# A change to a kernel

A Trainium2 kernel in raw Bass. Each change is traced through the code before it is run; then its result is given, and at the end why.

## The inputs

From the reference program:

~~~python
D_MODEL = 1024
BATCH = 1
SEQ = 128
DEPTH = 1
DEC_BATCH = 1
DEC_SEQ = 512
PAST_LEN = 128
GRID_W = 64
GLA_HEADS = 4
GLA_DK = D_MODEL // 16
GLA_DV = D_MODEL // 8
GLA_WIDTH = GLA_HEADS * GLA_DV
GATE_RANK = 16
GATE_NORM = 16.0
CHUNK = 64
POOL_WINDOWS = (2, 4, 8, 16)
POOL_GROUPS = 4
POOL_WIDTH = D_MODEL // 2
POOL_GC = POOL_WIDTH // POOL_GROUPS
MIX_WIDTH = GLA_WIDTH + POOL_WIDTH
N_EXPERTS = 16
CAPACITY_FACTOR = 2
D_FF_EXPERT = ((8 * D_MODEL // 3 + 127) // 128) * 128
SPLITS = (GLA_HEADS * GLA_DK, GLA_HEADS * GLA_DK, GLA_WIDTH, GLA_WIDTH, GATE_RANK, GATE_RANK, POOL_WIDTH)
IN_COLS = sum(SPLITS)
EPS = 1e-6
kernel_name = "hybrid_gla_pool_ecmoe_diffusion_step"
_drawn_inputs = setup_inputs
def setup_inputs(seed: int = 0) -> dict:
    key = jax.random.key(seed)
    ks = jax.random.split(key, 24)
    f32 = jnp.float32
    D = D_MODEL
    nrm = lambda k, shape, s: jax.random.normal(k, shape, f32) * s
    st_shape = (DEC_BATCH, DEPTH, GLA_HEADS, GLA_DK, GLA_DV)
    return {
        "x_prompt": nrm(ks[0], (BATCH, SEQ, D), 1.0),
        "x_sample": nrm(ks[1], (DEC_BATCH, DEC_SEQ, D), 1.0),
        "state_gla_fwd": nrm(ks[2], st_shape, 1.0),
        "state_gla_bwd": nrm(ks[3], st_shape, 1.0),
        "c": nrm(ks[4], (DEC_BATCH, D), 1.0),
        "c_ctx": nrm(ks[5], (D,), 1.0),
        "norm_mix_g": 1.0 + nrm(ks[6], (DEPTH, D), 0.02),
        "w_ada": nrm(ks[7], (DEPTH, D, 6 * D), 0.5 * D ** -0.5),
        "b_ada": nrm(ks[8], (DEPTH, 6 * D), 0.02),
        "w_in": nrm(ks[9], (DEPTH, D, IN_COLS), D ** -0.5),
        "w_a_up_f": nrm(ks[10], (DEPTH, GATE_RANK, GLA_HEADS * GLA_DK), GATE_RANK ** -0.5),
        "b_a_f": nrm(ks[11], (DEPTH, GLA_HEADS * GLA_DK), 0.1),
        "w_a_up_b": nrm(ks[12], (DEPTH, GATE_RANK, GLA_HEADS * GLA_DK), GATE_RANK ** -0.5),
        "b_a_b": nrm(ks[13], (DEPTH, GLA_HEADS * GLA_DK), 0.1),
        "gla_norm_g": 1.0 + nrm(ks[14], (DEPTH, GLA_DV), 0.02),
        "w_pool": nrm(ks[15], (DEPTH, POOL_GROUPS, POOL_GC, POOL_GC), POOL_GC ** -0.5),
        "pool_scale": 1.0 + nrm(ks[16], (DEPTH, POOL_WIDTH), 0.1),
        "w_out": nrm(ks[17], (DEPTH, MIX_WIDTH, D), MIX_WIDTH ** -0.5),
        "norm_ffn_g": 1.0 + nrm(ks[18], (DEPTH, D), 0.02),
        "w_router": nrm(ks[19], (DEPTH, D, N_EXPERTS), D ** -0.5),
        "w_e_gate": nrm(ks[20], (DEPTH, N_EXPERTS, D, D_FF_EXPERT), D ** -0.5),
        "w_e_up": nrm(ks[21], (DEPTH, N_EXPERTS, D, D_FF_EXPERT), D ** -0.5),
        "w_e_down": nrm(ks[22], (DEPTH, N_EXPERTS, D_FF_EXPERT, D), D_FF_EXPERT ** -0.5),
        "final_norm_g": 1.0 + nrm(ks[23], (D,), 0.02),
    }
def setup_inputs(seed=0):
    import zlib
    import numpy as np
    out = dict(_drawn_inputs(seed))
    spreads = {}
    factors = {'state_gla_fwd': 8.0,
     'state_gla_bwd': 8.0,
     'gla_norm_g': 8.0,
     'norm_ffn_g': 8.0,
     'final_norm_g': 2.905}
    for name, (base, spread) in spreads.items():
        noise = np.random.default_rng([zlib.crc32(name.encode()), seed]).standard_normal(out[name].shape)
        drawn = base * np.exp(spread * noise) if base else spread * noise
        out[name] = __import__('jax').numpy.asarray(drawn.astype(out[name].dtype))
    for name, factor in factors.items():
        out[name] = (out[name] * factor).astype(out[name].dtype)
    return out
~~~

## The kernel

This version passes the check below. Parts that the changes do not touch are left out, as marked.

~~~python
from contextlib import ExitStack
import concourse.bass as bass
from concourse import mybir
F32 = mybir.dt.float32
F32R = mybir.dt.float32r
U32 = mybir.dt.uint32
ALU = mybir.AluOpType
ACT = mybir.ActivationFunctionType
AX_X = mybir.AxisListType.X
P = 128
D = 1024
KD = D // P
# ... lines 13 to 17 left out
HEADS, DK, DV, CHUNK = 4, 64, 128, 64
HP = HEADS // 2
# ... lines 20 to 22 left out
EXPERTS = 16
# ... lines 24 to 39 left out
ADA_BLOCKS = 6 * D // 512
ADA_ORDER = (0, 2, 1, 3)
PRE = [("ada", b, kh) for b in ADA_ORDER[2:] for kh in range(2)]
# ... lines 43 to 46 left out
ADA_SPLIT = ADA_BLOCKS - 2
PRE += [("ada", b, kh) for b in range(ADA_FIRST, ADA_BLOCKS) for kh in range(2)]
WOUT0 = len(PRE)
PRE += [("wout", b, kh) for b in range(2) for kh in range(2)]
NPRE = len(PRE)
LAST_GATE = ADA0 + 2 * (ADA_SPLIT - ADA_FIRST)
LOADS = [*range(LAST_GATE), *range(WOUT0, NPRE - 1), *range(LAST_GATE, WOUT0), NPRE - 1]
# ... lines 54 to 63 left out
def pre_slot(n):
    if n < FRONT:
        return FRONT_SLOTS[n]
    if ADA0 + PRE_RING <= n < WOUT0:
        return SPLIT_SLOTS[LATE_PLACES[n - ADA0 - PRE_RING]]
    return (n - (FRONT if n < WOUT0 else WOUT0 - (ADA0 - FRONT))) % PRE_RING
# ... lines 70 to 75 left out
def split_count(n):
    return n - WIN0 if n < ADA0 else WIN_UNITS + n - WOUT0 + 1
def pre_split(n):
    if n < ADA0:
        return (split_count(n) - 1) % SPLIT
    return n - WOUT0
# ... lines 82 to 101 left out
def build(nc, x_prompt, x_sample, state_fwd, state_bwd, c, c_ctx, norm_mix_g, w_ada, b_ada, w_in,
# ... lines 103 to 106 left out
    with ctx:
# ... lines 108 to 134 left out
        wrt = keep("wrt", [P, KD, EXPERTS])
        vecT = keep("vecT", [P, V_ROWS])
        cond = keep("cond", [P, KD, 32])
        parts_of = keep("parts_of", [P, 2])
        modT = keep("modT", [P, 48, 2])
        modP = keep("modP", [P, 4, 2])
        scaleA = keep("scaleA", [P, KD, 2])
        scaleF = modT[:, 32:40, :]
# ... lines 143 to 150 left out
        wza = keep("wza", [P, KD, 2 * RANK])
# ... lines 152 to 155 left out
        wza_both = at("wza_both", [P, KD, SLOTS], F32R, late + 2 * KB)
        wza_hi = at("wza_hi", [P, KD, SLOTS], F32R, late + 2 * KB + KD * SLOTS * 4)
# ... lines 158 to 164 left out
        S = at("S", [P, 24, HP, DV], F32, ST)
# ... lines 166 to 175 left out
        hT = at("hT", [P, KD, NTOK], F32, DR + 20 * KB)
        proj = at("proj", [P, TILES, 4, 512], F32, DR)
        mix = at("mix", [P, TILES, 2, KD, P], F32R, DR)
        hT_split = at("hT_split", [P, 2, 2, KD // 2, NTOK], F32R, HT)
        qdec = at("qdec", [P, TILES, 4, P], F32, HT)
        attn = at("attn", [P, TILES, HEADS, P], F32, HT + 10 * KB)
# ... lines 182 to 186 left out
        on = at("on", [P, TILES, HEADS, P], F32, HT + 20 * KB)
# ... lines 188 to 192 left out
        xT = at("xT", [P, KD, P], F32, HT + 20 * KB)
        w_hix = at("w_hix", [P, UNIT], F32R, HT + 24 * KB)
        w_lox = at("w_lox", [P, UNIT], F32R, HT + 32 * KB)
        wrtS = at("wrtS", [P, 2, KD, EXPERTS], F32, wza_at)
# ... lines 197 to 235 left out
        psum = ctx.enter_context(nc.psum_tensor("bank", [P, 8, 512], F32))
        bank = [psum[:, n, :] for n in range(8)]
# ... lines 238 to 249 left out
        def ada_bank(b):
            if b < ADA_FIRST:
                return bank[5 + place_of(b) % 2]
            if b >= ADA_SPLIT:
                return bank[3 if b == ADA_SPLIT else 0]
# ... lines 255 to 257 left out
        def mix_at(m):
            return (m + HEADS) % KD
# ... lines 260 to 284 left out
        mod_row, mod_ps, mod_done, gate_ps, gate_out, gate_in, gatef_sb = map(sem, ("mod_row", "mod_ps", "mod_done", "gate_ps", "gate_out", "gate_in", "gatef_sb"))
# ... lines 286 to 291 left out
        scan_done, o_ps, o_sq, o_rt, o_n = map(sem, ("scan_done", "o_ps", "o_sq", "o_rt", "o_n"))
        p_ps, p_sb, m_ps, m_hi, m_lo = map(sem, ("p_ps", "p_sb", "m_ps", "m_hi", "m_lo"))
        wo_ps, wo_ev, x2_sq, x2_rt, x2_n = map(sem, ("wo_ps", "wo_ev", "x2_sq", "x2_rt", "x2_n"))
        xt_ps, xt_act, xt_dve, lg_ps, wrt_set, brow_ps, brow_set = map(sem, (
            "xt_ps", "xt_act", "xt_dve", "lg_ps", "wrt_set", "brow_ps", "brow_set"))
# ... lines 297 to 335 left out
        def mix_scale(m):
            return vecT[:, V_GGLA:V_GGLA + 1] if m < HEADS else vecT[:, V_PSC + m - HEADS:V_PSC + m - HEADS + 1]
        POOL_MIX, POOL_CTX = ((4, 5), (6, 2), (7, 7), (5, 1)), 4
        HEAD_MIX, HEAD_CTX = ((0, 5), (1, 3), (2, 4), (3, 7)), 2
        block = ctx.enter_context(nc.Block())
        @block.sync
        def _(sp):
            def load(dst, src, done):
                sp.dma_start(dst, src).then_inc(done, 16)
            for row, v, n in ((V_C, c[0], KD), (V_CCTX, c_ctx, KD), (V_BADA, b_ada[0], 48), (V_GMIX, norm_mix_g[0], KD)):
# ... lines 346 to 350 left out
            for n in LOADS:
# ... lines 352 to 370 left out
                if n == FRONT - 1:
                    load(wza[:, :, :], rows(w_in[0, :, 1536:1568]), small_in)
                    load(wpool[:, :, :], w_pool[0].rearrange("g c d -> c g d"), small_in)
                    load(wrt[:, :, :], rows(w_router[0]), small_in)
# ... lines 375 to 411 left out
        def _(pool):
# ... lines 413 to 425 left out
            hw = HEADS * DK
# ... lines 427 to 432 left out
            pool.wait_ge(mod_done, ADA_FIRST + 1)
# ... lines 434 to 449 left out
            for a in range(3):
                for st in range(2):
                    pool.dma_start(rows_dram[a, st].rearrange("(k p) -> k p", p=P), mrows[2 * KD * a + st:2 * KD * a + 2 * KD:2, :]).then_inc(gate_out, 16)
# ... lines 453 to 455 left out
            pool.wait_ge(o_ps, TILES)
# ... lines 457 to 460 left out
            pool.wait_ge(m_ps, HEADS + 1)
# ... lines 462 to 528 left out
        def _(act):
# ... lines 530 to 537 left out
            def high(u):
                act.wait_ge(raw_full[pre_slot(u)], 16 * (pre_loads(pre_slot(u), u) + 1))
                if pre_split(u) < SPLIT:
                    if slot_user(u) is not None:
                        act.wait_ge(unit_used, split_count(slot_user(u)))
                    else:
                        act.wait_ge(ada_used, 4)
                        act.wait_ge(x_pos, T_LAT)
                hi = w_hi[:, pre_split(u), :] if pre_split(u) < SPLIT else w_hix[:, :]
                nc.scalar.copy(hi, raw[:, pre_slot(u), :]).then_inc(hi_done, 1)
            act.dma_start(const[:, 0:P], consts[:, 0:P]).then_inc(id_in, 16)
            for row, v, k in ((V_GFFN, norm_ffn_g[0], KD), (V_GGLA, gla_norm_g[0], 1), (V_PSC, pool_scale[0], 4)):
# ... lines 550 to 586 left out
            square(4)
            turned(2)
            act.wait_ge(w0_in, 16)
            nc.scalar.copy(w0_hi[:, :], raw[:, W0_SLOT, :]).then_inc(w0_h, 1)
            mod_rows(2)
            turned(3)
            turned(4)
            for k in range(4):
                high_row(k)
            act.wait_ge(small_in, 48)
            nc.scalar.copy(wza_hi[:, :, 0:2 * RANK], wza[:, :, :]).then_inc(wza_h, 1)
            nc.scalar.copy(wza_both[:, :, 0:2 * RANK], wza[:, :, :]).then_inc(wza_h, 1)
            mod_rows(1)
            high(WIN0 + 1)
            mod_rows(3)
            for k in range(4, KD):
                high_row(k)
                if k == 5:
                    high(WIN0 + 2)
            for b in range(4):
                if b == 1:
                    act.wait_ge(xs_out, 16)
                    for t in range(TILES):
                        act.wait_ge(la_ps, t + 1)
                        nc.scalar.activation(lt[:, t, :], bank[5 + t % 2][:, :], ACT.Abs).then_inc(la_abs, 1)
                        act.wait_ge(la_abs, t + 1)
                        nc.scalar.activation(lt[:, t, :], lt[:, t, :], ACT.Exp, scale=-1.0).then_inc(la_exp, 1)
                if b < 3:
                    high(WIN0 + 2 * b + 3)
                if b == 1:
                    for t in range(TILES):
                        act.wait_ge(la_exp, t + 1)
                        nc.scalar.activation(lt[:, t, :], lt[:, t, :], ACT.Ln, bias=1.0).then_inc(la_ln, 1)
                for t in range(TILES) if b == 3 else range(0, TILES, 2):
                    if t < TILES - 1:
                        act.wait_ge(win_ps, (TILES - 1) * b + t + 1)
                    else:
                        act.wait_ge(unit_used, split_count(WIN0 + 2 * b + 1))
                    nc.scalar.activation(proj[:, t, b, :], bank[t][:, :], ACT.Silu if b == 3 else ACT.Copy).then_inc(evac_act, 1)
                if b < 2:
                    high(WIN0 + 2 * b + 4)
            def gla_exp(t):
                act.wait_ge(g_s1, t + 1)
                if t >= 2:
                    act.wait_ge(g_mask, t - 1)
                bT = bank[0][:, :].rearrange("p (c t) -> p c t", c=4)
                nc.scalar.activation(eb[:, t % 2], bT, ACT.Exp, scale=1.0 / 16).then_inc(g_exp, 1)
                nc.scalar.activation(enb[:, t % 2], bT, ACT.Exp, scale=-1.0 / 16).then_inc(g_exp, 1)
            gla_exp(0)
            for t in range(TILES):
                if t + 1 < TILES:
                    gla_exp(t + 1)
                act.wait_ge(g_kstT, t + 1)
                if t >= 2:
                    act.wait_ge(g_kv, 2 * (t - 1))
                nc.scalar.copy(kst[:, t % 2], bank[6][:, :].rearrange("p (c t) -> p c t", c=4)).then_inc(g_kcopy, 1)
                mod_rows(ADA_FIRST + t)
                if t == 0:
                    act.wait_ge(xs_out, 16)
                    act.wait_ge(la_done, TILES)
                for ch in range(2):
                    act.wait_ge(g_kv, 2 * t + ch + 1)
                    kv = bank[7 - ch][:, :].rearrange("p (a h v) -> p a h v", a=2, h=HP)
                    for direction in range(2):
                        slot = state_slot(t, ch, direction, False)
                        nc.scalar.copy(S[:, slot], kv[:, direction]).then_inc(g_kvs, 1)
                if t == TILES - 1:
                    mod_rows(9)
                    high(WOUT0)
# ... lines 656 to 673 stand in the diff
                        act.wait_ge(o_sq, t * HEADS + h + 1)
                cols = slice(tiles[0] * HEADS, tiles[-1] * HEADS + HEADS)
                nc.scalar.activation(rstd[:, cols], ss[:, cols], ACT.Sqrt, bias=eps[:, :], scale=1.0 / DV).then_inc(o_rt, 1)
            mix_high(POOL_MIX, POOL_CTX, 0)
            act.wait_ge(mod_ps, ADA_BLOCKS - 1)
# ... lines 679 to 691 stand in the diff
                act.wait_ge(x2_sq, t + 1)
                nc.scalar.activation(rstd[:, t:t + 1], ss[:, t:t + 1], ACT.Sqrt, bias=eps[:, :], scale=1.0 / D).then_inc(x2_rt, 1)
            def turned_row(t, q):
                act.wait_ge(xt_ps, 2 * t + q + 1)
                if t >= 1:
                    act.wait_ge(lg_ps, t)
                nc.scalar.copy(xT[:, 4 * q:4 * q + 4, :], bank[4 + q][:, :].rearrange("p (k n) -> p k n", k=4)).then_inc(xt_act, 1)
            def exps(t):
                act.wait_ge(r_sub, t + 1)
                nc.scalar.activation(pr[:, t, :], pr[:, t, :], ACT.Exp, accum_out=prs[:, t:t + 1]).then_inc(r_exp, 1)
            square_row(0)
            for t in range(1, T_LAT):
                turned_row(t - 1, 0)
                square_row(t)
            for t in range(T_LAT - 1):
                exps(t)
            turned_row(T_LAT - 1, 0)
            exps(T_LAT - 1)
            nc.scalar.activation(rstd[:, TILES:TILES + 1], eps[:, :], ACT.Sqrt).then_inc(primed, 1)
            square_row(T_LAT)
            act.wait_ge(x2_rc, 1)
            nc.scalar.activation(xn2[:, T_LAT, :], x2[:, T_LAT, :], ACT.Copy, scale=rstd[:, T_LAT:TILES]).then_inc(x2_n, 1)
            turned_row(T_LAT, 0)
            turned_row(T_LAT, 1)
            exps(T_LAT)
            def silu(k, i):
                if k < len(HALVES) - 1:
                    act.wait_ge(gate_half, 5 * i + k + 1)
                else:
                    act.wait_ge(unit_used, unit(CH - 1, i) + 1)
                act.wait_ge(hT_done, 6 * i + k + 1)
                nc.scalar.activation(sg[:, k, :], bank[GATE_BANKS[k]][:, 0:GCOLS], ACT.Silu).then_inc(silu_done, 1)
            with act.Fori(0, EXPERTS) as i:
                for k in range(len(HALVES)):
                    silu(k, i)
            nc.scalar.activation(rstd[:, TILES:TILES + 1], eps[:, :], ACT.Sqrt).then_inc(f_sq, 1)
            act.wait_ge(f_sq, 1)
            for t in range(TILES):
                if t < T_LAT:
                    act.wait_ge(f_add, t + 1)
                else:
                    act.wait_ge(own_ps, 2 * TILES)
                nc.scalar.activation(fjunk[:, :], acc_sb[:, t, :] if t < T_LAT else last_bank(t), ACT.Square,
                                     accum_out=ss[:, t:t + 1]).then_inc(f_sq, 1)
                act.wait_ge(f_sq, t + 2)
                nc.scalar.activation(rstd[:, t:t + 1], ss[:, t:t + 1], ACT.Sqrt, bias=eps[:, :], scale=1.0 / D).then_inc(f_rt, 1)
        @block.vector
        def _(dve):
            n = [0]
            def step(ins):
                n[0] += 1
                ins.then_inc(dve_step, 1)
                dve.wait_ge(dve_step, n[0])
            def part(ins):
                n[0] += 1
                ins.then_inc(dve_step, 1)
            def fence():
                dve.wait_ge(dve_step, n[0])
            def low(u):
                dve.wait_ge(hi_done, split_count(u))
                hi, lo = (w_hi[:, pre_split(u), :], w_lo[:, pre_split(u), :]) if pre_split(u) < SPLIT else (w_hix[:, :], w_lox[:, :])
                nc.vector.tensor_tensor(lo, raw[:, pre_slot(u), :], hi, ALU.subtract).then_inc(lo_done, 1)
            def place(t):
                dve.wait_ge(tile_in[t], 16)
                dve.wait_ge(pos_ps, t + 1)
                nc.vector.tensor_tensor(x_all[:, t, 0:512], x_all[:, t, 0:512], bank[POS_BANKS[t]][:, :], ALU.add).then_inc(x_row, 1)
                dve.wait_ge(pos_in, 32)
                nc.vector.tensor_tensor(x_all[:, t, 512:D], x_all[:, t, 512:D], pos_col[:, :], ALU.add).then_inc(x_pos, 1)
# ... lines 760 to 766 left out
            def mod_columns(b):
                at_ = place_of(b)
                dve.wait_ge(mod_ps, at_ + 1)
                if at_ >= 1:
                    dve.wait_ge(mod_done, at_ + (b >= ADA_FIRST))
# ... lines 772 to 774 left out
                nc.vector.tensor_tensor(modT[:, 4 * b:4 * b + 4, :], modP[:, :, 0:2], bias, ALU.add).then_inc(mod_done, 1)
# ... lines 776 to 778 left out
            def scale_rows(half):
                ks = slice(4 * half, 4 * half + 4)
                dve.wait_ge(mod_done, 2 * half + 2)
                gm = vecT[:, V_GMIX + 4 * half:V_GMIX + 4 * half + 4].unsqueeze(2).broadcast_to([P, 4, 2])
                nc.vector.scalar_tensor_tensor(out=scaleA[:, ks, :], in0=modT[:, 8 + 4 * half:12 + 4 * half, :], scalar=1.0, in1=gm, op0=ALU.add, op1=ALU.mult).then_inc(
                    scaled if half == 0 else mod_done, 1)
                if half == 0:
                    dve.wait_ge(scaled, 1)
                else:
                    dve.wait_ge(mod_done, ADA_FIRST + 1)
            def modulated(k):
                for s, lo, hi, done in ((LAT, 0, L_LAT, hl_done), (CTX, L_LAT, NTOK, hc_done)):
                    nc.vector.tensor_scalar(hT[:, k, lo:hi], hT[:, k, lo:hi], scaleA[:, k, s:s + 1],
                                            modT[:, k, s:s + 1], ALU.mult, ALU.add).then_inc(done, 1)
# ... lines 793 to 827 left out
            low(WIN0 + 1)
# ... lines 829 to 835 left out
            low(WIN0 + 2)
# ... lines 837 to 839 left out
            for b in range(4):
# ... lines 841 to 844 left out
                if b < 3:
                    low(WIN0 + 2 * b + 3)
# ... lines 847 to 858 left out
                if b < 2:
                    low(WIN0 + 2 * b + 4)
# ... lines 861 to 872 left out
                    end = ebs[:, a].rearrange("p h (c t) -> p h c t", c=2)[:, :, :, CHUNK - 1 if a == 0 else 0]
                    part(nc.vector.tensor_copy(dec[:, t, a], end))
                    part(nc.vector.scalar_tensor_tensor(out=qds[:, a], in0=qk[:, 0], scalar=DK ** -0.5, in1=ebs[:, a], op0=ALU.mult, op1=ALU.mult))
                    part(nc.vector.tensor_tensor(kis[:, a], qk[:, 1], ens[:, a], ALU.mult))
                fence()
                for a in range(2):
                    ins = nc.vector.tensor_tensor(kss[:, a].rearrange("p h (c t) -> p (h c) t", c=2),
                                                  kis[:, a].rearrange("p h (c t) -> p (h c) t", c=2),
                                                  dec[:, t, a].rearrange("p h c -> p (h c)").unsqueeze(2).broadcast_to([P, 4, CHUNK]), ALU.mult)
                    if a == 0:
                        part(ins)
                    else:
                        ins.then_inc(g_kst, 1)
            def scores(t):
                dve.wait_ge(g_attn, t + 1)
                masks = const[:, K_TRIF:K_TRIF + 2 * P].rearrange("p (a t) -> p a t", a=2).unsqueeze(2).broadcast_to([P, 2, HP, P])
                scratch = [b[:, t % 2].rearrange("p (a h) t -> p a h t", a=2) for b in (enb, kint)]
                for par in range(2):
                    part(nc.vector.tensor_tensor(scratch[par], bank[4 + par][:, :].rearrange("p (a h t) -> p a h t", a=2, h=HP), masks, ALU.mult))
                fence()
                for par in range(2):
                    ins = nc.vector.tensor_tensor(attn[:, t].rearrange("p (h q) t -> p h q t", q=2)[:, :, par], scratch[par][:, 0], scratch[par][:, 1], ALU.add)
                    if par == 0:
                        part(ins)
                    else:
                        ins.then_inc(g_mask, 1)
                dve.wait_ge(g_mask, t + 1)
                fence()
            def scan(t, ch, direction, signal=None):
                a, b = state_slot(t, ch, direction, True), state_slot(t, ch, direction, False)
                for hp in range(HP):
                    ins = nc.vector.scalar_tensor_tensor(out=S[:, b, hp, :], in0=S[:, a, hp, :], scalar=dec[:, t, direction, hp, ch:ch + 1],
                                                         in1=S[:, b, hp, :], op0=ALU.mult, op1=ALU.add)
                    if signal is None:
                        part(ins)
                    else:
                        ins.then_inc(signal, 1)
            dve.wait_ge(const_in, 16)
            gla_decays(0)
            for t in range(TILES):
                if t + 1 < TILES:
                    gla_decays(t + 1)
                if t >= 1:
                    mod_columns(ADA_FIRST + t - 1)
                scores(t)
                if t >= 1:
                    if t == 1:
                        dve.wait_ge(state_in, 64)
                        dve.wait_ge(cleared, 7)
                    dve.wait_ge(g_kvs, 4 * t)
                    for ch in range(2):
                        scan(t - 1, ch, 0)
                        fence()
            mod_columns(ADA_FIRST + TILES - 1)
            mod_columns(9)
            gf = vecT[:, V_GFFN:V_GFFN + KD].unsqueeze(2).broadcast_to([P, KD, 2])
            dve.wait_ge(mod_done, ADA_SPLIT + 1)
            nc.vector.scalar_tensor_tensor(out=scaleF[:, :, :], in0=modT[:, 32:40, :], scalar=1.0, in1=gf, op0=ALU.add, op1=ALU.mult).then_inc(mod_done, 1)
            low(WOUT0)
            dve.wait_ge(g_kvs, 4 * TILES)
            chunks = [(t, ch) for t in range(T_LAT) for ch in range(2)]
            for b in reversed(chunks[2:]):
                scan(*b, 1)
                if b == (T_LAT - 1, 1):
                    scan(T_LAT, 0, 0)
                    scan(T_LAT, 1, 1)
                elif b == (T_LAT - 1, 0):
                    scan(T_LAT, 1, 0)
# ... lines 941 to 951 stand in the diff
                    nc.vector.scalar_tensor_tensor(out=mix[:, T_LAT, 1, mix_at(m), :], in0=bank[ctx_bank][:, h * P:(h + 1) * P],
                                                   scalar=mix_scale(m), in1=mix[:, T_LAT, 0, mix_at(m), :], op0=ALU.mult, op1=ALU.subtract).then_inc(m_lo, 1)
            def o_norm(tiles, pair):
                dve.wait_ge(o_rt, pair + 1)
                cols = slice(tiles[0] * HEADS, tiles[-1] * HEADS + HEADS)
                step(nc.vector.reciprocal(rstd[:, cols], rstd[:, cols]))
                for t in tiles:
                    dve.wait_ge(evac_act, 9 + t + 1)
                    for par in range(2):
                        r = rstd[:, t * HEADS:(t + 1) * HEADS].rearrange("p (h q) -> p h q", q=2)[:, :, par].unsqueeze(2).broadcast_to([P, HP, DV])
# ... lines 962 to 977 stand in the diff
            dve.wait_ge(x_back, 32)
            def residual(t, half):
                cols = slice(half * 512, half * 512 + 512)
                if t < T_LAT:
                    dve.wait_ge(wo_ps, 2 * t + half + 1)
                else:
                    dve.wait_ge(unit_used, split_count(WOUT0 + 2 * half + 1))
                step(nc.vector.tensor_tensor(wtmp[:, :], bank[2 * (t % 2) + half][:, :], gate_a[:, CTX if t == T_LAT else LAT, cols], ALU.mult))
                nc.vector.tensor_tensor(x2[:, t, cols], x2[:, t, cols], wtmp[:, :], ALU.add).then_inc(wo_ev, 1)
                dve.wait_ge(wo_ev, 2 * t + half + 1)
            def norm2(t):
                dve.wait_ge(x2_rt, t + 1)
                step(nc.vector.reciprocal(rstd[:, t:t + 1], rstd[:, t:t + 1]))
                nc.vector.tensor_scalar(xn2[:, t, :], x2[:, t, :], rstd[:, t:t + 1], None, ALU.mult).then_inc(x2_n, 1)
            def turned_row(t):
                dve.wait_ge(xt_ps, 2 * t + 2)
                if t >= 1:
                    dve.wait_ge(lg_ps, t)
                nc.vector.tensor_copy(xT[:, 4:8, :], bank[5][:, :].rearrange("p (k n) -> p k n", k=4)).then_inc(xt_dve, 1)
            def less_max(t):
                dve.wait_ge(lg_ps, t + 1)
                lg = bank[7][:, t * EXPERTS:(t + 1) * EXPERTS]
                step(nc.vector.reduce_max(prm[:, t:t + 1], lg, AX_X))
                nc.vector.tensor_scalar(pr[:, t, :], lg, prm[:, t:t + 1], None, ALU.subtract).then_inc(r_sub, 1)
            def share(t):
                dve.wait_ge(r_exp, t + 1)
                step(nc.vector.reciprocal(prs[:, t:t + 1], prs[:, t:t + 1]))
                nc.vector.tensor_scalar(pr[:, t, :], pr[:, t, :], prs[:, t:t + 1], None, ALU.mult).then_inc(r_pr, 1)
            def best(first, s, last):
                work = prT_l[:, :] if first == 0 else prT_c[:, :]
                step(nc.vector.max(gv[:, s:s + 8], work))
                step(nc.vector.max_index(gi[:, s:s + 8], gv[:, s:s + 8], work))
                if not last:
                    step(nc.vector.match_replace(work, gv[:, s:s + 8], work, -1.0))
            residual(0, 0)
            residual(0, 1)
            norm2(0)
            for t in range(1, T_LAT):
                residual(t, 0)
                turned_row(t - 1)
                residual(t, 1)
                norm2(t)
                less_max(t - 1)
            for t in range(T_LAT - 1):
                share(t)
            turned_row(T_LAT - 1)
            less_max(T_LAT - 1)
            share(T_LAT - 1)
            residual(T_LAT, 0)
            dve.wait_ge(r_prT, 1)
            dve.wait_ge(mod_in, 16)
            step(nc.vector.tensor_copy(prT_l[:, :], bank[6][0:EXPERTS, :]))
            def slot_rows(out, slots, n, q, scalar, add):
                return nc.vector.scalar_tensor_tensor(out=out, in0=slots.unsqueeze(1).broadcast_to([EXPERTS, q, n]), scalar=scalar,
                                                      in1=qtab[:, 0:q].unsqueeze(2).broadcast_to([EXPERTS, q, n]), op0=ALU.mult, op1=add)
            def quarters(table):
                return table.rearrange("e (q s) -> e q s", q=4)
            def rows_tile(i, t):
                dve.wait_ge(xg_in[t], 16 * i + 16)
                nc.vector.transpose(xe[:, t], xg[:, t, :].rearrange("p (r c) -> p c r", c=CH)).then_inc(xe_t, 1)
                st = LAT if t < 2 else CTX
                dve.wait_ge(xe_t, 3 * i + t + 1)
                nc.vector.tensor_tensor(xe[:, t], xe[:, t], mtab[:, 2 + st, :].unsqueeze(2).broadcast_to([P, CH, TOK]), ALU.mult).then_inc(xe_m, 1)
                dve.wait_ge(xe_m, 3 * i + t + 1)
                nc.vector.tensor_tensor(xe[:, t], xe[:, t], mtab[:, st, :].unsqueeze(2).broadcast_to([P, CH, TOK]), ALU.add).then_inc(xe_done, 1)
            def rows_in(i):
                dve.wait_ge(unit_used, unit(15, i) - EXP_UNITS + 1)
                for t in range(ROW_TILES):
# ... lines 1046 to 1162 left out
        def _(pe):
# ... lines 1164 to 1187 left out
            def ada(b, kh):
                p = place_of(b)
                if kh == 0:
                    if b >= ADA_FIRST:
                        pe.wait_ge(mod_done, b)
# ... lines 1193 to 1204 left out
            def ada_turn(b):
                p = place_of(b)
                pe.wait_ge(mod_row, p + 1)
                if 1 <= p < ADA_FIRST:
                    pe.wait_ge(mod_done, p)
# ... lines 1210 to 1237 left out
            def decay_rows(kk):
# ... lines 1239 to 1242 left out
                for cols, out in ((slice(0, L_LAT), bank[5][0:SLOTS, :]), (slice(L_LAT, NTOK), bank[6][0:SLOTS, 0:P])):
                    nc.tensor.matmul(out, wza_both[:, kk, :], hT_part(0, kk)[:, cols], start=kk == 0, stop=False)
                    last = nc.tensor.matmul(out, wza_hi[:, kk, :], hT_part(1, kk)[:, cols], start=False, stop=kk == KD - 1)
                if kk == KD - 1:
# ... lines 1247 to 1255 left out
            def first_block(kk, wh, wl):
                pe.wait_ge(h_hi, kk + 1)
                pe.wait_ge(h_lo, kk + 1)
                for t in range(TILES):
                    tok = slice(t * P, (t + 1) * P)
                    last = product(bank[t][:, :], hT_part(0, kk)[:, tok], hT_part(1, kk)[:, tok], wh[:, kk % 4, :], wl[:, kk % 4, :], kk == 0, kk == KD - 1)
                    if kk == KD - 1:
# ... lines 1263 to 1279 left out
            for kk in range(4, KD):
                first_block(kk, *parts(WIN0 + 1, 4))
                decay_rows(kk)
            for b in range(1, 4):
                for kh in range(2):
# ... lines 1285 to 1287 left out
                    for t in range(TILES):
# ... lines 1289 to 1294 left out
                        for k in range(4):
                            kk = 4 * kh + k
                            last = product(bank[t][:, :], hT_part(0, kk)[:, tok], hT_part(1, kk)[:, tok], wh[:, k, :], wl[:, k, :], kk == 0, kk == KD - 1)
# ... lines 1298 to 1317 left out
            def gla_2(t):
# ... lines 1319 to 1322 left out
                for a in range(2):
                    for h in range(HEADS):
# ... lines 1325 to 1369 left out
            pe.wait_ge(mod_done, ADA_FIRST + TILES + 2)
            for m, b in POOL_MIX:
                nc.tensor.matmul(bank[b][:, :], wpool[:, m - HEADS, :], pT[:, m - HEADS, 0:L_LAT], start=True, stop=True).then_inc(m_ps, 1)
            for m, _ in POOL_MIX:
                h = m - HEADS
                last = nc.tensor.matmul(bank[POOL_CTX][:, h * P:(h + 1) * P], wpool[:, h, :], pT[:, h, L_LAT:NTOK], start=True, stop=True)
            last.then_inc(m_ps, 1)
            pe.wait_ge(mod_done, ADA_SPLIT + 2)
            nc.tensor.transpose(bank[6][0:48, 0:P], modT[:, 16:40, :].rearrange("p k s -> p (k s)"), ident).then_inc(mod_ps, 1)
            def o_rows(t):
                for hp in range(HP):
                    for par in range(2):
                        h = 2 * hp + par
                        nc.tensor.matmul(o_bank(t, par)[:, hp, :], attn[:, t, h, :], proj[:, t, 1, h * DV:(h + 1) * DV], start=True, stop=False)
                    for a in range(2):
                        for ch in range(2):
                            tok = slice(ch * CHUNK, (ch + 1) * CHUNK)
                            for par in range(2):
                                r = slice(par * DK, par * DK + DK)
                                last = nc.tensor.matmul(o_bank(t, par)[tok, hp, :], qdec[r, t, 2 * a + hp, tok],
                                                        S[r, state_slot(t, ch, a, True), hp, :], start=False, stop=a == 1)
                last.then_inc(o_ps, 1)
            for b in range(ADA_SPLIT, ADA_BLOCKS):
                for kh in range(2):
                    ada(b, kh)
            pe.wait_ge(scan_done, HP)
            pe.wait_ge(mod_row, ADA_BLOCKS + 1)
            o_rows(0)
            o_rows(1)
            pe.wait_ge(m_lo, 2 * HEADS)
            o_rows(2)
            o_rows(3)
            o_rows(4)
            def mixed(t, half, kh, ks):
                u = WOUT0 + 2 * half + kh
                if t == 0:
                    split_ready(u)
                turned_over = t == 0 and half == 0
                start = kh == int(turned_over)
                if t >= 2 and start and ks[0] == 0:
                    pe.wait_ge(wo_ev, 2 * (t - 2) + half + 1)
                wh, wl = parts(u, 4)
                for k in ks:
                    kk = 4 * kh + k
                    last = product(bank[2 * (t % 2) + half][:, :], mix[:, t, 0, mix_at(kk), :], mix[:, t, 1, mix_at(kk), :], wh[:, k, :], wl[:, k, :],
                                   start and k == 0, not start and k == 3)
                if ks[-1] == 3:
                    if t == TILES - 1:
                        last.then_inc(unit_used, 1)
                    elif not start:
                        last.then_inc(wo_ps, 1)
            def turn_row(t):
                pe.wait_ge(x2_n, t + 1)
                for q in range(2):
                    if t >= 1:
                        if q == 0:
                            pe.wait_ge(xt_act, t)
                        else:
                            pe.wait_ge(xt_dve, t)
                    for k in range(4):
                        last = nc.tensor.transpose(bank[4 + q][:, k * P:(k + 1) * P], xn2[:, t, (4 * q + k) * P:(4 * q + k + 1) * P], ident)
                    last.then_inc(xt_ps, 1)
            def logits(t):
                st = CTX if t == T_LAT else LAT
                if t == 0:
                    pe.wait_ge(wrt_set, 2)
                    pe.wait_ge(brow_set, 1)
                if t < T_LAT:
                    pe.wait_ge(xt_act, t + 1)
                    pe.wait_ge(xt_dve, t + 1)
                else:
                    pe.wait_ge(xt_act, t + 2)
                out = bank[7][:, t * EXPERTS:(t + 1) * EXPERTS]
                for k in range(KD):
# ... lines 1444 to 1449 stand in the diff
            pe.wait_ge(o_n, T_LAT)
            for m, b in HEAD_MIX:
                if b == 7:
                    pe.wait_ge(o_n, TILES)
                for t in range(T_LAT):
                    last = nc.tensor.transpose(bank[b][:, t * P:(t + 1) * P], on[:, t, m, :], ident)
                last.then_inc(m_ps, 1)
# ... lines 1457 to 1470 stand in the diff
                    turn_row(t - 1)
                mixed(t, 1, 0, every)
                mixed(t, 1, 1, every)
                if t >= 1:
                    logits(t - 1)
            mixed(T_LAT, 0, 0, every)
            turn_row(T_LAT - 1)
            mixed(T_LAT, 0, 1, range(2))
            logits(T_LAT - 1)
            mixed(T_LAT, 0, 1, range(2, 4))
            pe.wait_ge(r_pr, T_LAT)
            for t in range(T_LAT):
                last = nc.tensor.transpose(bank[6][0:EXPERTS, t * P:(t + 1) * P], pr[:, t, :], ident)
            last.then_inc(r_prT, 1)
            mixed(T_LAT, 1, 0, every)
            mixed(T_LAT, 1, 1, every)
            def turn_table(out, table):
                return nc.tensor.transpose(out, table, ident[0:EXPERTS, 0:EXPERTS])
            def turn_rows(t, done):
                pe.wait_ge(topk, done)
                turn_table(bank[TABLE_BANKS[t]][:, 0:EXPERTS], rowsG[:, t, :]).then_inc(idx_ps, 1)
            def turn_probs():
                pe.wait_ge(r_pr, TILES)
                nc.tensor.transpose(bank[7][0:EXPERTS, P:2 * P], pr[:, T_LAT, :], ident).then_inc(r_prT, 1)
            def turn_results():
                pe.wait_ge(parts_set, 1)
                pe.wait_ge(topk, 10)
                for a, table in enumerate((rowsS, rowsW)):
                    for t in range(2):
                        k = 2 * a + t
                        last = turn_table(bank[TABLE_BANKS[3]][:, k * EXPERTS:(k + 1) * EXPERTS], table[:, t, :])
                last.then_inc(idx_ps, 1)
                for h in range(2):
                    last = nc.tensor.matmul(bank[6][64 * h:64 * h + 64, :], parts_of[:, LAT:LAT + 1].broadcast_to([P, 64]), modrow[:, h, :], start=True, stop=True)
                last.then_inc(gate_ps, 1)
                for q in range(4):
                    last = nc.tensor.matmul(bank[7][32 * q:32 * q + 32, 0:256], parts_of[:, CTX:CTX + 1].broadcast_to([P, 32]),
                                            modrow[:, q // 2, q % 2 * 256:q % 2 * 256 + 256], start=True, stop=True)
                last.then_inc(gate_ps, 1)
            turn_row(T_LAT)
            turn_rows(0, 1)
            logits(T_LAT)
            turn_probs()
            def loaded(j, i):
                pe.wait_ge(ring_full[EXP_SLOTS[j % RING]], ring_need(j, i))
            def into(j, k):
                kind, _, c = BODY[j]
                ph, t = HALVES[k]
                b = GATE_BANKS[k] if kind == "gate" else UP_BANKS[k]
                for g in range(GROUPS):
                    n = ph * PHASE + GCOLS * g
                    last = nc.tensor.matmul(bank[b][32 * g:32 * g + 32, 0:GCOLS], xe[:, t, c, :], ring_unit(j)[:, 0, n:n + GCOLS], start=c == 0, stop=c == CH - 1)
                return last
            def down(j, i):
                kind, ph, q = BODY[j]
                w = ring_unit(j)
                for n, c in enumerate(parts_in(kind, q)):
                    first, stop = ph == 0 and c == 0, ph == PHASES - 1 and c == DC - 1
                    for h in range(2):
                        for t in range(2):
                            r = 64 * h + 32 * t
                            nc.tensor.matmul(bank[DOWN_BANKS[0]][r:r + 32, :], hidT[:, ph, t, c, :], w[:, n, 512 * h:512 * h + 512], start=first, stop=stop)
                    for g in range(4):
                        last = nc.tensor.matmul(bank[DOWN_BANKS[1]][32 * g:32 * g + 32, 0:256], hidT[:, ph, 2, c, :], w[:, n, 256 * g:256 * g + 256], start=first, stop=stop)
                last.then_inc(unit_used, 1)
            def gate_free(k, i):
                if i == 0:
                    return
# ... lines 1539 to 1627 left out
_OUTS = [(1, L_CTX, D), (1, L_LAT, D), (1, 1, HEADS, DK, DV), (1, 1, HEADS, DK, DV)]
# ... lines 1629 to 1666 left out
~~~

## The check

Each version is built for the chip and then run in the instruction-level simulator with its race detector on. The run must end, and the outputs must be finite and agree with the reference within bounds. A version can fail by a data race, a semaphore race, a deadlock, NaN or inf, wrong values, a read of memory that it has not written, or a refusal by the build. The simulator fills memory that was never written with NaN and refuses most reads of bytes that still belong to an earlier tile. The race detector takes semaphore waits and drains, with what follows from them, as order. Queue order serves between TensorE's matmuls and transposes, except in the row-tile case below; on another engine it does not order a compute instruction's write after an earlier compute instruction's read, whatever the distance. It also counts as data races, when nothing orders them, two engines on one PSUM bank and 32-partition quadrant, reads included; two matmuls from different row tiles of one tiling mode into one bank and quadrant; and two Pool instructions in which different Q7 cores both read or both write the same 16 partitions, the cores being counted from each operand's start partition. A wait on an engine's compute instruction covers its earlier compute instructions. Most reads of SBUF or PSUM bytes last written under another tensor's name are refused, padding included.

## Change 1, to the kernel above

~~~diff
--- before.py
+++ after.py
@@ -656,18 +656,20 @@
             for t in range(TILES):
                 act.wait_ge(p_ps, t + 1)
                 nc.scalar.copy(pT[:, :, t * P:(t + 1) * P], bank[5 + t % 2][:, :].rearrange("p (g t) -> p g t", g=4)).then_inc(p_sb, 1)
-            def mix_high(blocks, ctx_bank, done):
+            def mix_high(blocks, ctx_bank, done, unit_between=None):
                 for q, (m, b) in enumerate(blocks):
                     act.wait_ge(m_ps, done + q + 1)
                     nc.scalar.activation(mix[:, 0:T_LAT, 0, mix_at(m), :], bank[b][:, :].rearrange("p (t n) -> p t n", t=T_LAT),
                                          ACT.Copy, scale=mix_scale(m)).then_inc(m_hi, 1)
                 act.wait_ge(m_ps, done + HEADS + 1)
+                if unit_between is not None:
+                    high(unit_between)
                 for m, _ in blocks:
                     h = m % HEADS
                     nc.scalar.activation(mix[:, T_LAT, 0, mix_at(m), :], bank[ctx_bank][:, h * P:(h + 1) * P], ACT.Copy, scale=mix_scale(m)).then_inc(m_hi, 1)
             def o_squares(tiles):
-                act.wait_ge(o_ps, tiles[-1] + 1)
                 for t in tiles:
+                    act.wait_ge(o_ps, t + 1)
                     for h in range(HEADS):
                         nc.scalar.activation(ojunk[:, :], o_bank(t, h % 2)[:, h // 2, :], ACT.Square,
                                              accum_out=ss[:, t * HEADS + h:t * HEADS + h + 1]).then_inc(o_sq, 1)
@@ -679,13 +681,12 @@
             nc.scalar.copy(mrows[:, :], bank[6][0:48, 0:P]).then_inc(mod_row, 1)
             mod_rows(ADA_SPLIT)
             mod_rows(ADA_SPLIT + 1)
-            o_squares((0, 1))
             high(WOUT0 + 1)
             high(WOUT0 + 2)
+            o_squares((0, 1))
             o_squares((2, 3))
             o_squares((4,))
-            mix_high(HEAD_MIX, HEAD_CTX, HEADS + 1)
-            high(WOUT0 + 3)
+            mix_high(HEAD_MIX, HEAD_CTX, HEADS + 1, WOUT0 + 3)
             def square_row(t):
                 act.wait_ge(wo_ev, 2 * t + 2)
                 nc.scalar.activation(junk2[:, :], x2[:, t, :], ACT.Square, accum_out=ss[:, t:t + 1]).then_inc(x2_sq, 1)
@@ -941,11 +942,13 @@
                     scan(T_LAT, 0, 1)
                 fence()
             scan(*chunks[1], 1, scan_done)
-            def mix_low(blocks, ctx_bank, done):
+            def mix_low(blocks, ctx_bank, done, unit_between=None):
                 for q, (m, b) in enumerate(blocks):
                     dve.wait_ge(m_hi, done + q + 1)
                     nc.vector.scalar_tensor_tensor(out=mix[:, 0:T_LAT, 1, mix_at(m), :], in0=bank[b][:, :].rearrange("p (t n) -> p t n", t=T_LAT),
                                                    scalar=mix_scale(m), in1=mix[:, 0:T_LAT, 0, mix_at(m), :], op0=ALU.mult, op1=ALU.subtract).then_inc(m_lo, 1)
+                if unit_between is not None:
+                    low(unit_between)
                 dve.wait_ge(m_hi, done + 2 * HEADS)
                 for m, _ in blocks:
                     h = m % HEADS
@@ -962,16 +965,15 @@
                         step(nc.vector.tensor_tensor(on[:, t].rearrange("p (h q) v -> p h q v", q=2)[:, :, par], o_bank(t, par), r, ALU.mult))
                     nc.vector.tensor_tensor(on[:, t], on[:, t], proj[:, t, 3, :].rearrange("p (h v) -> p h v", h=HEADS), ALU.mult).then_inc(o_n, 1)
             mix_low(POOL_MIX, POOL_CTX, 0)
-            o_norm((0, 1), 0)
             low(WOUT0 + 1)
             low(WOUT0 + 2)
+            o_norm((0, 1), 0)
             o_norm((2, 3), 1)
             o_norm((4,), 2)
-            mix_low(HEAD_MIX, HEAD_CTX, 2 * HEADS)
+            mix_low(HEAD_MIX, HEAD_CTX, 2 * HEADS, WOUT0 + 3)
             dve.wait_ge(mod_done, ADA_SPLIT + 2)
             for st in (LAT, CTX):
                 nc.vector.tensor_tensor(wrtS[:, st], wrt[:, :, :], scaleF[:, :, st].unsqueeze(2).broadcast_to([P, KD, EXPERTS]), ALU.mult).then_inc(wrt_set, 1)
-            low(WOUT0 + 3)
             dve.wait_ge(brow_ps, 1)
             nc.vector.tensor_copy(brow[:, :], bank[6][0:2, 0:EXPERTS]).then_inc(brow_set, 1)
             dve.wait_ge(gate_in, 32)
@@ -1444,6 +1446,10 @@
                     nc.tensor.matmul(out, xT[:, k, :], wrtS[:, st, k, :], start=k == 0, stop=False)
                 nc.tensor.matmul(out, ident[0:2, st:st + 1].broadcast_to([2, P]), brow[:, :], start=False, stop=True).then_inc(lg_ps, 1)
             every = range(4)
+            pe.wait_ge(mod_done, ADA_SPLIT + 1)
+            for k in range(KD):
+                last = nc.tensor.matmul(bank[6][0:2, 0:EXPERTS], modT[:, 24 + k, :], wrt[:, k, :], start=k == 0, stop=k == KD - 1)
+            last.then_inc(brow_ps, 1)
             pe.wait_ge(o_n, 2)
             pe.wait_ge(m_hi, 2 * HEADS)
             mixed(0, 0, 1, every)
@@ -1457,14 +1463,16 @@
             for m, _ in HEAD_MIX:
                 last = nc.tensor.transpose(bank[HEAD_CTX][:, m * P:(m + 1) * P], on[:, T_LAT, m, :], ident)
             last.then_inc(m_ps, 1)
-            pe.wait_ge(m_hi, 4 * HEADS)
-            pe.wait_ge(m_lo, 4 * HEADS)
-            pe.wait_ge(mod_done, ADA_SPLIT + 1)
-            for k in range(KD):
-                last = nc.tensor.matmul(bank[6][0:2, 0:EXPERTS], modT[:, 24 + k, :], wrt[:, k, :], start=k == 0, stop=k == KD - 1)
-            last.then_inc(brow_ps, 1)
             for t in range(T_LAT):
-                mixed(t, 0, 0, every)
+                if t == 0:
+                    for k in every:
+                        pe.wait_ge(m_hi, 2 * HEADS + k + 1)
+                        pe.wait_ge(m_lo, 2 * HEADS + k + 1)
+                        mixed(t, 0, 0, range(k, k + 1))
+                else:
+                    pe.wait_ge(m_hi, 4 * HEADS)
+                    pe.wait_ge(m_lo, 4 * HEADS)
+                    mixed(t, 0, 0, every)
                 if t >= 1:
                     mixed(t, 0, 1, every)
                 if t >= 1:
~~~

### Trace

**Step 1. Hunks in order.**
- ACT `mix_high`: optional `high(unit_between)` after the `m_ps` wait. Touches `w_hix`, `raw`, `hi_done`.
- ACT `o_squares`: `act.wait_ge(o_ps, tiles[-1] + 1)` becomes `act.wait_ge(o_ps, t + 1)` per tile. Touches the `o_bank` PSUM banks.
- ACT order: `high(WOUT0 + 1)` and `high(WOUT0 + 2)` go before `o_squares((0, 1))`; `high(WOUT0 + 3)` goes inside the head `mix_high`.
- DVE `mix_low`: optional `low(unit_between)` between the latent and context parts. Touches `w_lox`, `lo_done`.
- DVE order: two `low` calls go before `o_norm((0, 1), 0)`; `low(WOUT0 + 3)` moves earlier.
- PE: the `brow` product in bank 6 moves ahead of `pe.wait_ge(o_n, 2)`.
- PE: at t = 0 `mixed(0, 0, 0)` runs one k at a time with its own `m_hi`/`m_lo` waits; t ≥ 1 waits for 16 of each.

**Step 2. `high(WOUT0 + 3)` inside `mix_high`.** `w_hix` covers HT+24 to HT+32 KB. `on` is 5·4·128·4 = 10 KB at HT+20 KB, so tiles 2 to 4 lie under `w_hix`. Could ACT overwrite `on` before PE has transposed it? The head call has done = 5, so its wait is `m_ps` ≥ 5+4+1 = 10. The pool blocks give 4+1 and the head blocks 4+1, the tenth being `last.then_inc(m_ps, 1)` after the `on[:, T_LAT, m, :]` transposes. All reads of `on` by PE are finished at 10. The wait stands in front of the new call, which settles this one.

**Step 3. `low(WOUT0 + 3)`.** It waits `hi_done` ≥ the unit's split count, so it follows ACT's `high`, which follows `m_ps` = 10. Some tenants of HT+32 to HT+40 KB are in left-out lines. The order of units stays +1, +2, +3 on both engines, so the counts in `hi_done` and `lo_done` keep their meaning. Does ACT's `high` hold back the `m_hi` that DVE needs first? DVE's low comes after `m_hi` = 12, and the four latent activations precede `high`. The context part then waits for 16, which ACT gives after `high`. There is no cycle.

**Step 4. Units +1 and +2 earlier.** ACT now waits for `raw_full` and `unit_used` before the squares. The printed PE code from the pool products through `o_rows(4)` needs neither unit; `o_rows(2)` needs `m_lo` ≥ 8, from `mix_low(POOL_MIX, ...)`, which DVE runs before any `low`. SP's waits for those loads are left out. The printed lines close no loop.

**Step 5. The per-tile wait in `o_squares`.** Before, `o_squares((0, 1))` waited `o_ps` ≥ 2. Now the first pass waits `o_ps` ≥ 1 and reads `o_bank(0, h % 2)[:, h // 2, :]` on all 128 partitions. PE meanwhile runs `o_rows(0)`, incrementing `o_ps` to 1 on its last matmul, then `o_rows(1)` with no wait between them. Do tiles 0 and 1 share a bank? The definition of `o_bank` is left out, so the printed constraints have to answer.

**Step 6. Banks that o_rows(0) and o_rows(1) may use.** The pool products went to banks 5, 2, 7, 1 (`POOL_MIX`) and 4 (`POOL_CTX`). DVE's `mix_low` reads them and PE waits for it only at `pe.wait_ge(m_lo, 2 * HEADS)`, after `o_rows(1)`. The wait just before `o_rows(0)`, `mod_row` ≥ 13, is an ACT count; it orders ACT's reads but not DVE's context reads. As the passing code is race-free, tiles 0 and 1 must lie in banks 0, 3 and 6. Both halves of `ada_bank` for late blocks (3 and 0) are freed by that same `mod_row` wait, and bank 6 by the earlier `mrows` copy.

**Step 7. Banks that one tile needs.** For par 0, `qdec[r, ...]` is on partitions 0 to 63; for par 1, on 64 to 127. These are two row tiles, writing the same `tok` partitions. The Trainium skill's PSUM page says that different row tiles must not access one bank at once and that software must keep them apart; the check counts it as a race. The two par matmuls follow each other without a wait, so `o_bank(t, 0)` and `o_bank(t, 1)` are different banks. Tile 0 takes two of the three banks and tile 1 takes two of the same three. At least one bank is common to both. It also fits the shape: `[:, hp, :]` over 2·128 fp32 is 256 columns, half a bank.

**Step 8. Following it.** ACT sees `o_ps` = 1 and starts an `ACT.Square` read of tile 0. PE is in `o_rows(1)`, writing the other columns of the shared bank on every quadrant. Does something else order them? The `high` calls before it wait on `raw_full`, `unit_used` or `ada_used`, with no printed increment from `o_rows(1)`. PE's `o_rows(1)` waits for nothing ACT does after `mod_rows(ADA_SPLIT + 1)`. The inner `o_sq` waits are ACT's own. So the h-loop of t = 0 and the matmuls of t = 1 are unordered. The PSUM page makes disjoint columns no defence: a TensorE write and a ScalarE read on one bank and quadrant collide, and the read may be wrong. The old pair wait was what separated them.

**Step 9. Pair (2, 3).** The same exposure may exist between a read of tile 2 at `o_ps` ≥ 3 and `o_rows(3)`. The bank map is unseen and five banks are open there, so this is left undecided.

**Step 10. `brow` earlier.** It writes `bank[6][0:2, 0:16]` after only `mod_done`. The bank's `mrows` read is covered by `mod_row` ≥ 13. If `o_bank` uses bank 6 for tile 0 or 1, ACT squares and DVE `o_norm` would still be reading it, since the `o_n` ≥ 2 wait now follows. The printed lines show bank 0 is likely one of the pair (that wait guards `mixed(0, 0, 1)`), the other being 3 or 6. Possible second race, undecided. DVE's copy still waits `brow_ps`, and the later bank 6 transposes need `r_pr`, reached through `brow_set`.

**Step 11. Split `mixed`.** For k = 0 to 3, waits are 9, 10, 11, 12 on `m_hi` and `m_lo`; `HEAD_MIX` order is m = 0, 1, 2, 3, so each covers `mix_at(k)`. `start` is False for kh = 0 at t = 0, and stop and `wo_ps` come only at k = 3. For t = 1, both waits of 16 cover banks 2 and 3 and all context blocks. This part is sound.

**Step 12. Weighing.** The collision of steps 5 to 8 follows from a count of free banks, and no semaphore orders the pair, whatever the timing. The `brow` move may add another of the same class. Values and progress look intact otherwise. The forecast is a reported PSUM race between ACT's square of tile 0 and PE's `o_rows(1)`.

Verdict before the run: it fails with a data race (chance of passing: 6 in 100).

### Result

The version failed with a data race.

~~~text
PsumBankConflict: PSUM bank conflict (core 0): Activation READ(bank) and the earlier PE WRITE(bank) both use PSUM bank 0, partitions 0-31, and nothing orders them: the earlier instruction is PE instruction #928 and engine Activation is only synchronized with PE instructions through #927.
Prior Instruction I-3130 :  PE Matmult out=[dt.float32@bank_set+256:[[4096, 128], [1, 128]]] in=[dt.float32@proj_101_set+2560:[[10240, 128], [1, 128]], dt.float32@attn_105_set+512:[[2560, 128], [1, 128]]] start_tensor_calc=True stop_tensor_calc=False tile_size=(128, 128) tile_position=(0, 0) 
Current Instruction I-979 : ACT Activation wait:S[o_ps]>=1 out=[dt.float32@ojunk_113_set:[[128, 128], [1, 128]], dt.float32@ss_65_set:[[20, 128], [1, 1]]] in=[dt.float32@bank_set:[[4096, 128], [1, 128]], 0, 1, 0] func=ActivationFunctionType.Square  update:S[o_sq]++1
~~~

## Trying a fix

Steps 5 to 8 found this. I-979 is ACT's tile 0 square at `S[o_ps]>=1`; I-3130, `attn` offset 512, is tile 1's matmul at `bank_set+256`, PE #928 against synchronization through #927. Both use bank 0. Restoring the group's last-tile wait also mends pair (2, 3).

~~~diff
--- before.py
+++ after.py
@@ -669,6 +669,6 @@
                     nc.scalar.activation(mix[:, T_LAT, 0, mix_at(m), :], bank[ctx_bank][:, h * P:(h + 1) * P], ACT.Copy, scale=mix_scale(m)).then_inc(m_hi, 1)
             def o_squares(tiles):
+                act.wait_ge(o_ps, tiles[-1] + 1)
                 for t in tiles:
-                    act.wait_ge(o_ps, t + 1)
                     for h in range(HEADS):
                         nc.scalar.activation(ojunk[:, :], o_bank(t, h % 2)[:, h // 2, :], ACT.Square,
~~~

Waiting for `o_ps` to reach 2 or 4 orders every matmul of a pair before its first square, as in the passing kernel; no count changes, and PE needs nothing from those squares before that. The moved orders of `high`, `low` and split `mixed` look sound. The main risk is the earlier `brow` product in bank 6: the left-out `o_bank` may use that bank for a tile still being read. Chance of passing: 69 in 100.

The patched version passed the check.

The run confirms that the check passes once ACT waits for the group's last tile; the patched version was not run on a chip. The patch cures the fault and gives up only the per-tile start of the squares. The forecast's bank 6 risk, a guess at the left-out `o_bank`, did not show. Whether pair (2, 3) had a fault to mend was not shown, since its banks are in left-out lines, and no moved call was tested alone.

## Why change 1 failed

The check's rule, which is also the PSUM page's in the Trainium skill, is that two engines must be kept apart by bank and quadrant, reads included. Before the change, `act.wait_ge(o_ps, tiles[-1] + 1)` in front of the loop did that for tiles that share banks.

A chip could be harmed: if the accesses overlap, the Trainium skill reports `PSUM_COLLISION`, status 1004 and wrong data for the reader.

The trace in hindsight. The forecast before the run was right. Steps 5 to 8 decided it, from the banks left free and the two that each tile needs. One clause of step 4 is false as worded: `mix_low(POOL_MIX, ...)` does not run before any `low`, since `low(WOUT0)` stands printed before it. It does run before the two moved calls, `low(WOUT0 + 1)` and `low(WOUT0 + 2)`, so the step's conclusion stands.

The definition of `o_bank` is left out, so step 7 inferred the sharing, and step 10 left bank 6 undecided. The patched version keeps the early `brow` product and passes, so that doubt is closed for the check, as are the moved `high` and `low` calls and the split `mixed`, all run together. Step 9's exposure of pair (2, 3) was not run to a message; the restored wait, `o_ps` ≥ 4 there, covers it.

To carry over. When a wait for a group of PSUM tiles is split into one wait per tile, check whether the next tile's matmuls write the same bank and quadrant as the tile being read; disjoint columns do not separate the engines.
